# A change to a kernel

A Trainium2 kernel in Tile. Each change is traced through the code before it is run; then its result is given, and at the end why.

## The inputs

From the reference program:

~~~python
D_MODEL = 1024
BATCH = 1
SEQ = 2048
DEPTH = 2
HEAD_DIM = 64
N_HEADS = D_MODEL // HEAD_DIM
MEM_LEN = 256
MEM_HEADS = 4
SB_HEADS = (N_HEADS - MEM_HEADS) // 2
DIFF_HEADS = (N_HEADS - MEM_HEADS) // 2
DIFF_QK_DIM = HEAD_DIM // 2
DIFF_V_DIM = 2 * DIFF_QK_DIM
SWA_Q_HEADS = N_HEADS - MEM_HEADS
SWA_KV_HEADS = SWA_Q_HEADS // 4
SWA_GROUP = SWA_Q_HEADS // SWA_KV_HEADS
WINDOW = 128
BLOCK = 128
ROPE_THETA = 500000.0
ROPE_FRACTION = 4
MIX_WIDTH = N_HEADS * HEAD_DIM
DEEPNORM_ALPHA = (2 * DEPTH) ** 0.25
DEEPNORM_BETA = (8 * DEPTH) ** -0.25
LN_EPS = 1e-5
NEG_BIG = -1e30
N_EVEN = (DEPTH + 1) // 2
N_ODD = DEPTH // 2
EVEN_WIDTHS = (SB_HEADS * HEAD_DIM, SB_HEADS * HEAD_DIM, SB_HEADS * HEAD_DIM,
               DIFF_HEADS * 2 * DIFF_QK_DIM, DIFF_HEADS * 2 * DIFF_QK_DIM, DIFF_HEADS * DIFF_V_DIM,
               MEM_HEADS * HEAD_DIM, MIX_WIDTH)
EVEN_VALUE_SLOTS = (2, 5)
ODD_VALUE_SLOTS = (2,)
EVEN_IN = sum(EVEN_WIDTHS)
ODD_IN = sum(ODD_WIDTHS)
def setup_inputs(seed: int = 0) -> dict:
    key = jax.random.key(seed)
    ks = jax.random.split(key, 16)
    def nrm(k, shape, std):
        return std * jax.random.normal(k, shape, jnp.float32)
    fan = D_MODEL ** -0.5
    x = nrm(ks[0], (BATCH, SEQ, D_MODEL), 1.0)
    mem = nrm(ks[1], (BATCH, MEM_LEN, D_MODEL), 1.0)
    offsets = jax.random.randint(ks[2], (BATCH, 1), 0, 4096, dtype=jnp.int32)
    positions = offsets + jnp.arange(SEQ, dtype=jnp.int32)[None, :]
    memkv_scale = jnp.concatenate([jnp.ones((MEM_HEADS * HEAD_DIM,), jnp.float32),
                                   jnp.full((MEM_HEADS * HEAD_DIM,), DEEPNORM_BETA, jnp.float32)])
    out_std = MIX_WIDTH ** -0.5 * DEEPNORM_BETA
    return {
        'x': x,
        'mem': mem,
        'positions': positions,
        'w_in_even': nrm(ks[3], (N_EVEN, D_MODEL, EVEN_IN), fan) * _col_scale(EVEN_WIDTHS, EVEN_VALUE_SLOTS),
        'w_memkv_even': nrm(ks[4], (N_EVEN, D_MODEL, 2 * MEM_HEADS * HEAD_DIM), fan) * memkv_scale,
        'diff_lambda_even': nrm(ks[5], (N_EVEN, 4, DIFF_QK_DIM), 0.1),
        'diff_subln_even': 1.0 + nrm(ks[6], (N_EVEN, DIFF_V_DIM), 0.02),
        'w_out_even': nrm(ks[7], (N_EVEN, MIX_WIDTH, D_MODEL), out_std),
        'ln_g_even': 1.0 + nrm(ks[8], (N_EVEN, D_MODEL), 0.02),
        'ln_b_even': nrm(ks[9], (N_EVEN, D_MODEL), 0.02),
        'w_in_odd': nrm(ks[10], (N_ODD, D_MODEL, ODD_IN), fan) * _col_scale(ODD_WIDTHS, ODD_VALUE_SLOTS),
        'w_memkv_odd': nrm(ks[11], (N_ODD, D_MODEL, 2 * MEM_HEADS * HEAD_DIM), fan) * memkv_scale,
        'sinks_odd': nrm(ks[12], (N_ODD, SWA_Q_HEADS), 0.5),
        'w_out_odd': nrm(ks[13], (N_ODD, MIX_WIDTH, D_MODEL), out_std),
        'ln_g_odd': 1.0 + nrm(ks[14], (N_ODD, D_MODEL), 0.02),
        'ln_b_odd': nrm(ks[15], (N_ODD, D_MODEL), 0.02),
    }
def setup_inputs(seed=0):
    import zlib
    import numpy as np
    out = dict(_drawn_inputs(seed))
    spreads = {}
    factors = {'mem': 7.758,
     'w_memkv_even': 8.0,
     'diff_lambda_even': 8.0,
     'diff_subln_even': 8.0,
     'ln_g_even': 3.0,
     'ln_b_even': 2.848,
     'w_memkv_odd': 8.0,
     'sinks_odd': 64.0,
     'w_out_odd': 3.693,
     'ln_g_odd': 8.247,
     'ln_b_odd': 8.228}
    for name, (base, spread) in spreads.items():
        noise = np.random.default_rng([zlib.crc32(name.encode()), seed]).standard_normal(out[name].shape)
        drawn = base * np.exp(spread * noise) if base else spread * noise
        out[name] = jnp.asarray(drawn.astype(out[name].dtype))
    for name, factor in factors.items():
        out[name] = (out[name] * factor).astype(out[name].dtype)
    return out
~~~

## The kernel

This version passes the check below. Parts that the changes do not touch are left out, as marked.

~~~python
import math
from contextlib import ExitStack, contextmanager
import concourse.bass as bass
import concourse.tile as tile
from concourse import mybir
F32 = mybir.dt.float32
F32R = mybir.dt.float32r
BF16 = mybir.dt.bfloat16
I32 = mybir.dt.int32
AF = mybir.ActivationFunctionType
ALU = mybir.AluOpType
AX = mybir.AxisListType
S = 2048
D = 1024
P = 128
NB = S // P
TC = 512
NT = S // TC
NEG = -1e30
ALPHA = 4.0 ** 0.25
EPS = 1e-5
LAMBDA_INIT = 0.8 - 0.6 * math.exp(-0.3 * 0)
TWO_PI = 2.0 * math.pi
# ... lines 24 to 26 left out
MAGIC = 12582912.0
MIX = "VP"
EVAC_C = "AAAV"
FILL = 0.95
SHUF_D = [4, 5, 6, 7, 0, 1, 2, 3] + list(range(8, 32))
SHUF_S = [8, 9, 10, 11, 12, 13, 14, 15, 0, 1, 2, 3, 4, 5, 6, 7] + list(range(16, 32))
class Net:
    def __init__(self, ctx, tc, ins, out):
        self.tc = tc
        self.nc = tc.nc
        self.i = ins
        self.out = out
        self.sb = ctx.enter_context(tc.tile_pool(name="sb", bufs=1))
        self.dr = ctx.enter_context(tc.tile_pool(name="dr", bufs=1, space=bass.MemoryType.DRAM))
        self.n = 0
        self.turns = {}
    def nm(self, base):
        self.n += 1
        return f"{base}_{self.n}"
    @contextmanager
    def phase(self, bufs, banks):
        old = getattr(self, "state", None)
        with ExitStack() as ctx:
            pool = ctx.enter_context(self.tc.tile_pool(name=self.nm("ph"), bufs=1, reuse_waits="tile"))
            ps = ctx.enter_context(self.tc.tile_pool(name=self.nm("pp"), bufs=1, space=bass.MemoryType.PSUM, reuse_waits="tile"))
            self.state = ({**(old[0] if old else {}), **{k: (n, pool) for k, n in bufs.items()}}, {k: (n, ps) for k, n in banks.items()})
            yield
        self.state = old
    def t(self, tag, dt=F32, shape=None):
        width = {"big": 2048, "wo": 1024, "row": 2048, "xr": 2048, "ks": 2048, "ex": 2048,  "w": 1024, "w2": 2048, "rx": 1024, "gb": 1024, "kv": 2048, "cs": 1024, "vg": 1024}.get(tag, 512)
        n, pool = self.state[0][tag]
        return pool.tile([P, width] if shape is None else shape, dt, tag=tag, bufs=n, name=self.nm(tag))
    def psum(self, tag, shape=None):
        n, pool = self.state[1][tag]
        return pool.tile([P, 512] if shape is None else shape, F32, tag=tag, bufs=n, name=self.nm("ps" + tag))
    def tiny(self, w=8, dt=F32, tag="tiny", bufs=12):
        return self.sb.tile([P, w], dt, tag=tag, bufs=bufs, name=self.nm(tag))
    def dma(self, out, in_):
        out, in_ = (x.bitcast(F32) if x.dtype == F32R else x for x in (out, in_))
        self.nc.sync.dma_start(out, in_)
    def turn(self, key, pattern):
        k = self.turns.get(key, 0)
        self.turns[key] = k + 1
        return pattern[k % len(pattern)]
    def evac(self, out, in_, pattern="AV"):
        if self.turn(pattern, pattern) == "A":
            self.nc.scalar.copy(out, in_)
        else:
            self.nc.vector.tensor_copy(out, in_)
    def consts(self):
        nc, sb = self.nc, self.sb
        self.ident = sb.tile([P, P], F32, name="ident")
        self.dma(self.ident, self.i["consts"][0])
        self.identb = sb.tile([P, P], BF16, name="identb")
        nc.vector.tensor_copy(self.identb, self.ident)
        self.m_strict = sb.tile([P, P], BF16, name="m_strict")
        self.m_band = sb.tile([P, 2 * P], BF16, name="m_band")
        for k, dst in ((1, self.m_strict), (2, self.m_band[:, :P]), (3, self.m_band[:, P:])):
            t = self.t("c2")
            self.dma(t[:, :P], self.i["consts"][k])
            nc.vector.tensor_copy(dst, t[:, :P])
        self.m_causal = self.m_band[:, P:]
        self.freq = sb.tile([P, 2], F32, name="freq")
        self.dma(self.freq, self.i["freq"])
        self.halfpi = sb.tile([P, 1], F32, name="halfpi")
        nc.vector.memset(self.halfpi, math.pi / 2)
        self.zero = sb.tile([P, 1], F32, name="zero")
        nc.vector.memset(self.zero, 0.0)
        self.fold = sb.tile([P, 64], F32, name="fold")
        nc.vector.tensor_copy(self.fold, self.ident[:, :64])
        nc.vector.tensor_add(self.fold, self.fold, self.ident[:, 64:])
        self.mhalf = sb.tile([P, 8], F32, name="mhalf")
        nc.vector.memset(self.mhalf, -0.5)
        dl = self.t("c2")
        self.dma(dl[:, :128], self.i["dl"].partition_broadcast(P))
        pr = self.t("c2")[:, :64]
        dlv = dl[:, :128].rearrange("p (a b c) -> p a b c", a=2, b=2)
        nc.vector.tensor_mul(pr.rearrange("p (a c) -> p a c", a=2), dlv[:, :, 0, :], dlv[:, :, 1, :])
        sm = self.tiny(2)
        nc.vector.reduce_sum(sm, pr.rearrange("p (a c) -> p a c", a=2), axis=AX.X)
        ex = self.tiny(2)
        nc.scalar.activation(ex, sm, AF.Exp)
        self.nlam = sb.tile([P, 1], F32, name="nlam")
        nc.vector.tensor_sub(self.nlam, ex[:, 1:2], ex[:, 0:1])
        nc.vector.tensor_scalar_add(self.nlam, self.nlam, -LAMBDA_INIT)
        self.subg = sb.tile([P, 1], F32, name="subg")
        sg = self.tiny(1)
        for k in range(2):
            self.dma(sg[64 * k:64 * k + 64], self.i["subln"])
        nc.vector.tensor_scalar_mul(self.subg, sg, 1.0 - LAMBDA_INIT)
        self.sink = sb.tile([1, 12], F32, name="sink")
        self.dma(self.sink, self.i["sinks"].unsqueeze(0))
        self.ones = sb.tile([1, P], F32, name="ones")
        nc.vector.memset(self.ones, 1.0)
    def rope_tables(self, k, sink):
        nc = self.nc
        for t in range(NT):
            posi = self.t("c2", I32)
            self.dma(posi, self.i["pos"][t * TC:(t + 1) * TC].partition_broadcast(P))
            ang = self.t("c2")
            nc.vector.tensor_copy(ang, posi)
# ... lines 128 to 135 left out
            sink(t, n, ang)
    def wtile(self, src):
        nc = self.nc
        raw = self.t("w")
        self.dma(raw, src)
        hi = self.t("w", F32R)
        lo = self.t("w", F32R)
        nc.scalar.copy(hi, raw)
        nc.gpsimd.tensor_sub(lo, raw, hi.bitcast(F32))
        return (hi.rearrange("p (c f) -> p c f", c=8), lo.rearrange("p (c f) -> p c f", c=8))
    def split(self, raw, tag):
        nc = self.nc
        hi, lo = self.t(tag, F32R), self.t(tag, F32R)
        nc.scalar.copy(hi, raw)
        nc.vector.tensor_sub(lo, raw, hi.bitcast(F32))
        return hi, lo
    def load_x(self):
        self.xs = []
        for t in range(NT):
            row = []
            for h in range(2):
                raw = self.t("xr")
                self.dma(raw, self.i["xT"][t, h])
                row.append(self.split(raw, "big"))
            self.xs.append(row)
    def xpart(self, t, c, k, sl=slice(0, 512)):
        v = self.xs[t][c // 4][k].rearrange("p (c t) -> p c t", c=4)
        return v[:, c % 4, sl]
    def proj_t(self, w, t):
        ps = self.psum("mm")
        k = 0
        for c in range(8):
            for a, b in ((0, 0), (0, 1), (1, 0)):
                self.nc.tensor.matmul(ps, w[a][:, c, :], self.xpart(t, c, b), start=(k == 0), stop=(k == 23))
                k += 1
        return ps
    def spill_parts(self, ps, dst, t, scale=None):
        nc = self.nc
        hi = self.t("c2", F32R)
        lo = self.t("c2", F32R)
        if scale is None:
            nc.scalar.copy(hi, ps)
            nc.vector.tensor_sub(lo, ps, hi.bitcast(F32))
        else:
            nc.scalar.mul(hi, ps, scale)
            nc.vector.scalar_tensor_tensor(lo, ps, scale, hi.bitcast(F32), ALU.mult, ALU.subtract)
        self.dma(dst[0, :, t * TC:(t + 1) * TC], hi)
        self.dma(dst[1, :, t * TC:(t + 1) * TC], lo)
    def rope(self, ps, cs, sn, shuf, t):
        nc = self.nc
        sl = slice(t * TC, (t + 1) * TC)
        q = self.t("c2")
        nc.scalar.copy(q, ps)
        sw = self.t("c2")
        nc.vector.stream_shuffle(sw, q, shuf)
        nc.gpsimd.tensor_mul(q, q, cs[:, sl])
        nc.vector.tensor_mul(sw, sw, sn[:, sl])
        nc.vector.tensor_add(q, q, sw)
        return q
    def layer1_proj(self):
        nc, dr = self.nc, self.dr
        W = self.i["we"]
        self.load_x()
        self.rope2 = dr.tile([2, P, S], F32, name="rope2")
        self.sbq = [dr.tile([2, P, S], F32R, name=f"sbq{p}") for p in range(3)]
        self.sbk = [dr.tile([2, P, S], F32R, name=f"sbk{p}") for p in range(3)]
        self.dfq = [dr.tile([2, P, S], F32R, name=f"dfq{p}") for p in range(3)]
        self.dfk = [dr.tile([2, P, S], F32R, name=f"dfk{p}") for p in range(3)]
        self.om = dr.tile([2, P, S], F32, name="om")
        self.v1 = dr.tile([NB, P, 768], F32, name="v1")
        self.silu = [dr.tile([P, S], F32, name=f"silu{f}") for f in range(6)]
        self.m1 = dr.tile([8, P, S], F32, name="m1")
        side = self.memory()
        for p in range(3):
            for base, dst in ((0, self.sbq), (3, self.sbk)):
                w = self.wtile(W[base + p])
                for t in range(NT):
                    self.spill_parts(self.proj_t(w, t), dst[p], t)
                    if p or base:
                        next(side, None)
                        next(side, None)
        for _ in side:
            pass
        for g in range(3):
            self.values(g)
        cd, sd = self.t("xr"), self.t("xr")
        def sink_d(t, ab, ang):
            nc.scalar.activation(sd[:, t * TC:(t + 1) * TC], ang, AF.Sin)
            nc.scalar.activation(cd[:, t * TC:(t + 1) * TC], ab, AF.Sin, bias=self.halfpi, scale=-1.0)
        def sink_s(t, ab, ang):
            nc.scalar.activation(ang, ang, AF.Sin)
            nc.scalar.activation(ab, ab, AF.Sin, bias=self.halfpi, scale=-1.0)
            self.dma(self.rope2[0, :, t * TC:(t + 1) * TC], ab)
            self.dma(self.rope2[1, :, t * TC:(t + 1) * TC], ang)
        self.rope_tables(0, sink_d)
        self.rope_tables(1, sink_s)
        for p in range(3):
            for base, dst in ((9, self.dfq), (12, self.dfk)):
                w = self.wtile(W[base + p])
                for t in range(NT):
                    r = self.rope(self.proj_t(w, t), cd, sd, SHUF_D, t)
                    hi = self.t("c2", F32R)
                    lo = self.t("c2", F32R)
                    nc.scalar.copy(hi, r)
                    nc.gpsimd.tensor_sub(lo, r, hi.bitcast(F32))
                    self.dma(dst[p][0, :, t * TC:(t + 1) * TC], hi)
                    self.dma(dst[p][1, :, t * TC:(t + 1) * TC], lo)
        self.gates(W[20:28], self.silu, self.om, self.m1,
                   [(f, t) for f in range(6) for t in range(NT)] + [(f, t) for t in range(NT) for f in (6, 7)])
    def values(self, g):
        nc = self.nc
        wv = (self.t("xr", F32R, [P, 8, 256]), self.t("xr", F32R, [P, 8, 256]))
        for c in range(0, 8, 4):
            raw = self.t("w", F32, [P, 4, 256])
            self.dma(raw, self.i["wv"][g, :, c:c + 4, :])
            nc.scalar.copy(wv[0][:, c:c + 4, :], raw)
            nc.gpsimd.tensor_sub(wv[1][:, c:c + 4, :], raw, wv[0][:, c:c + 4, :].bitcast(F32))
        for b in range(NB):
            ps = self.psum("mm")
            k = 0
            for c in range(8):
                for x_, w_ in ((0, 0), (0, 1), (1, 0)):
                    lhs = self.xpart(b // 4, c, x_, slice((b % 4) * P, (b % 4 + 1) * P))
                    nc.tensor.matmul(ps[:, :256], lhs, wv[w_][:, c, :], start=(k == 0), stop=(k == 23))
                    k += 1
            v = self.t("c2")
            self.evac(v[:, :256], ps[:, :256])
            self.dma(self.v1[b, :, 256 * g:256 * g + 256], v[:, :256])
    def dup_parts(self, hi, lo, src, hh):
        nc = self.nc
        me, ot = slice(64 * hh, 64 * hh + 64), slice(64 - 64 * hh, 128 - 64 * hh)
        nc.scalar.copy(hi[me], src[me])
        nc.vector.tensor_sub(lo[me], src[me], hi[me].bitcast(F32))
        nc.scalar.copy(hi[ot], hi[me].bitcast(F32))
        nc.vector.tensor_copy(lo[ot], lo[me].bitcast(F32))
    def load_mem(self):
        raw = self.t("xr")
        self.dma(raw, self.i["memT"])
        return [x.rearrange("p (c t) -> p c t", c=8) for x in self.split(raw, "xr")]
    def memkv(self, W, parts):
        nc = self.nc
        mk = self.t("w2", F32R, [P, 4, 2, 256])
        mv = self.t("mv", F32, [P, 2, 256])
        for f in range(2):
            w = self.wtile(W[f])
            ps = self.psum("mm")
            k = 0
            for c in range(8):
                for a, b in ((0, 0), (0, 1), (1, 0)):
                    nc.tensor.matmul(ps[:, :256], w[a][:, c, :], parts[b][:, c, :], start=(k == 0), stop=(k == 23))
                    k += 1
            for hh in range(2):
                self.dup_parts(mk[:, 2 * f + hh, 0, :], mk[:, 2 * f + hh, 1, :], ps[:, :256], hh)
            yield
        for f in range(2):
            w = self.wtile(W[2 + f])
            for b in range(2):
                ps = self.psum("mm")
                k = 0
                for c in range(8):
                    for a, x_ in ((0, 0), (0, 1), (1, 0)):
                        nc.tensor.matmul(ps[:, :P], parts[x_][:, c, b * P:(b + 1) * P], w[a][:, c, :], start=(k == 0), stop=(k == 23))
                        k += 1
                nc.vector.tensor_copy(mv[:, b, f * P:(f + 1) * P], ps[:, :P])
            yield
        self.mkv = mk, mv
    def tblocks(self, blocks, pattern="AV"):
        ps = self.psum("tp")
        n = len(blocks)
        for j, b in enumerate(blocks):
            self.nc.tensor.transpose(ps[:, j * P:(j + 1) * P], b, self.ident)
        o = self.t("wT" if "wT" in self.state[0] else "c2")
        self.evac(o[:, :n * P], ps[:, :n * P], pattern)
        return o
    def softmax_pair(self, z, e, n0):
        nc = self.nc
        nmx = self.tiny(2)
        nc.vector.reduce_max(nmx, z[:, :, n0:], axis=AX.X, negate=True)
        s = self.tiny(2)
        for hh in range(2):
            nc.scalar.activation(e[:, hh, n0:], z[:, hh, n0:], AF.Exp, bias=nmx[:, hh:hh + 1], accum_out=s[:, hh:hh + 1])
        r = self.tiny(2)
        nc.vector.reciprocal(r, s)
        for hh in range(2):
            nc.vector.tensor_scalar_mul(e[:, hh, n0:], e[:, hh, n0:], r[:, hh:hh + 1])
    def mem_qb(self, qs, qcol, mk, mv, pv):
        nc = self.nc
        z = self.psum("z", [P, 2, 256])
        for hh in range(2):
            for k in range(2):
                nc.tensor.matmul(z[:, hh, :], qs[:, hh, qcol], mk[:, hh, k, :], start=(k == 0), stop=(k == 1))
        e = self.t("e" if "e" in self.state[0] else "c2", F32, [P, 2, 256])
        self.softmax_pair(z, e, 0)
        wT = self.tblocks([e[:, hh, b * P:(b + 1) * P] for hh in range(2) for b in range(2)])
        for b in range(2):
            for hh in range(2):
                nc.tensor.matmul(pv[64 * hh:64 * hh + 64, qcol], mv[:, b, 64 * hh:64 * hh + 64],
                                 wT[:, (2 * hh + b) * P:(2 * hh + b + 1) * P], start=(b == 0), stop=(b == 1))
    def load_qstack(self, src, t):
        qs = self.t("qs", F32R, [P, 2, 2, 512])
        for rep in range(2):
            for hh in range(2):
                self.dma(
                    qs[64 * rep:64 * rep + 64, hh, :, :],
                    src[:, 64 * hh:64 * hh + 64, t * TC:(t + 1) * TC].rearrange("k r t -> r k t"))
        return qs
    def stick_breaking(self):
        nc = self.nc
        for p in range(3):
            ks = []
            for hh in range(2):
                k_ = self.t("kv", F32R)
                for part in range(2):
                    self.dma(k_[64 * part:64 * part + 64], self.sbk[p][part, 64 * hh:64 * hh + 64, :])
                ks.append(k_)
            vp = self.t("kv", F32, [P, NB, P])
            self.dma(vp, self.v1[:, :, p * P:(p + 1) * P].rearrange("b k f -> k b f"))
            for t in range(NT - 1, -1, -1):
                qs = self.load_qstack(self.sbq[p], t)
                sl = self.load_silu(self.silu[p], t)
                pv = self.psum("pv")
                for qi in range(3, -1, -1):
                    qb = 4 * t + qi
                    qcol = slice(qi * P, (qi + 1) * P)
                    n = (qb + 1) * P
                    pr = [self.t("row") for _ in range(2)]
                    for hh in range(2):
                        nc.gpsimd.memset(pr[hh][:, n - 1:n], 1.0)
                    for c in range(qb // 4, -1, -1):
                        lo, hi = c * 512, min(n, c * 512 + 512)
                        m = hi - lo
                        ws = []
                        for hh in range(2):
                            z = self.psum("z")
                            diag = hi == n
                            for k in range(2):
                                nc.tensor.matmul(z[:, :m], qs[:, hh, k, qcol], ks[hh][:, lo:hi], start=(k == 0),
                                                 stop=(k == 1 and not diag))
                            if diag:
                                nc.tensor.matmul(z[:, m - P:m], self.identb, self.m_strict, start=False, stop=True)
                            w = self.t("wb")
                            nc.scalar.activation(w[:, :m], z[:, :m], AF.Sigmoid, scale=0.125)
                            nc.scalar.activation(z[:, :m], z[:, :m], AF.Sigmoid, scale=-0.125)
                            s0 = 1 if lo == 0 else 0
                            prr = pr[hh]
                            nc.vector.tensor_tensor_scan(
                                prr[:, lo + s0 - 1:hi - 1][:, ::-1], z[:, s0:m][:, ::-1], self.zero.to_broadcast([P, m - s0]),
                                prr[:, hi - 1:hi], ALU.mult, ALU.add)
                            eng = nc.gpsimd if self.turn("mul", "PPPPV") == "P" else nc.vector
                            eng.tensor_mul(w[:, :m], w[:, :m], prr[:, lo:hi])
                            ws.append(w)
                        wT = [self.tblocks([w[:, j * P:(j + 1) * P] for j in range(m // P)]) for w in ws]
                        for j in range(m // P):
                            blk = c * 4 + j
                            for hh in range(2):
                                nc.tensor.matmul(pv[64 * hh:64 * hh + 64, qcol], vp[:, blk, 64 * hh:64 * hh + 64],
                                                 wT[hh][:, j * P:(j + 1) * P],
                                                 start=(hi == n and j == 0), stop=(c == 0 and j == m // P - 1))
                mt = self.t("c2")
                nc.vector.tensor_mul(mt, pv, sl)
                self.dma(self.m1[p, :, t * TC:(t + 1) * TC], mt)
    def differential(self, filler):
        nc = self.nc
        scale = 32 ** -0.5
        for p in range(3):
# ... lines 401 to 408 left out
            for t in range(NT - 1, -1, -1):
# ... lines 410 to 416 left out
                for qi in range(3, -1, -1):
# ... lines 418 to 423 left out
                    for hc in range(4):
                        e = self.t("row")
                        mn = self.tiny(4, tag="mn", bufs=8)
                        for c in range(nch):
# ... lines 428 to 434 left out
                            nc.vector.tensor_scalar(e[:, lo:hi], z[:, :m], -scale, 3e38 if c == 0 else mn[:, c - 1:c],
                                                    ALU.mult, ALU.min, accum_out=mn[:, c:c + 1])
                        acc = s0[:, 2 * qi + hc // 2:2 * qi + hc // 2 + 1] if hc % 2 == 0 else s1[:, hc // 2:hc // 2 + 1]
                        nc.scalar.activation(e[:, :n], e[:, :n], AF.Exp, bias=mn[:, nch - 1:nch], scale=-1.0, accum_out=acc)
                        rows.append(e)
                    cf = self.tiny(2)
                    nc.vector.reciprocal(cf, s1)
                    nc.vector.scalar_tensor_tensor(cf, s0[:, 2 * qi:2 * qi + 2], self.nlam, cf, ALU.mult, ALU.mult)
                    for hh in range(2):
                        a, b = rows[2 * hh], rows[2 * hh + 1]
                        if self.turn("mix", MIX) == "V":
                            nc.vector.scalar_tensor_tensor(a[:, :n], b[:, :n], cf[:, hh:hh + 1], a[:, :n], ALU.mult, ALU.add)
                        else:
                            nc.gpsimd.tensor_mul(b[:, :n], b[:, :n], cf[:, hh:hh + 1].to_broadcast([P, n]))
                            nc.gpsimd.tensor_add(a[:, :n], a[:, :n], b[:, :n])
                    for c in range(nch):
# ... lines 451 to 453 left out
                        for j in range(nj):
                            blk = c * 4 + j
                            for hh in range(2):
                                nc.tensor.matmul(pv[64 * hh:64 * hh + 64, qcol], vp[:, blk, 64 * hh:64 * hh + 64],
                                                 wT[hh][:, j * P:(j + 1) * P],
                                                 start=(blk == 0), stop=(blk == qb))
                    filler(n)
                uT = self.t("c2")
                nc.scalar.copy(uT, pv)
                tp = self.psum("tp")
                for j in range(4):
                    nc.tensor.transpose(tp[:, j * P:(j + 1) * P], uT[:, j * P:(j + 1) * P], self.ident)
                sq = self.t("c2")
                nc.scalar.activation(sq, tp, AF.Square)
                v = self.tiny(8)
                nc.vector.reduce_sum(v, sq.rearrange("p (h d) -> p h d", d=64), axis=AX.X)
                t0 = self.tiny(8)
                nc.vector.scalar_tensor_tensor(t0, s0, EPS, s0, ALU.mult, ALU.mult)
                nc.vector.scalar_tensor_tensor(v, v, 1.0 / 64, t0, ALU.mult, ALU.add)
                nc.gpsimd.tensor_tensor(v, v, self.mhalf, ALU.pow)
                u = self.t("c2")
                nc.vector.tensor_mul(u.rearrange("p (h d) -> p h d", d=64), tp.rearrange("p (h d) -> p h d", d=64),
                                     v.unsqueeze(2).to_broadcast([P, 8, 64]))
                tb = self.psum("tp")
                for j in range(4):
                    nc.tensor.transpose(tb[:, j * P:(j + 1) * P], u[:, j * P:(j + 1) * P], self.ident)
                mt = self.t("c2")
                nc.vector.scalar_tensor_tensor(mt, tb, self.subg, sl, ALU.mult, ALU.mult)
                self.dma(self.m1[3 + p, :, t * TC:(t + 1) * TC], mt)
    def memory(self):
        parts = self.load_mem()
        for _ in self.memkv(self.i["wme"], parts):
            yield
        mk, mv = self.mkv
        def queries(f, t):
            if t == 0:
                self.mqw = self.wtile(self.i["we"][18 + f])
            q = self.t("c2")
            self.nc.scalar.mul(q, self.proj_t(self.mqw, t), 0.125)
            return f, t, self.qstack_from(q)
        todo = queries(0, 0)
        yield
        for f, t in [(f, t) for f in range(2) for t in range(NT)][1:] + [(None, None)]:
            ready = None
            if f is not None:
                ready = queries(f, t)
                yield
            f_, t_, qs = todo
            pv = self.psum("pv")
            for qi in range(4):
                self.mem_qb(qs, slice(qi * P, (qi + 1) * P), mk[:, 2 * f_:2 * f_ + 2], mv[:, :, f_ * P:(f_ + 1) * P], pv)
                if qi < 3:
                    yield
            o = self.t("c2")
            self.evac(o, pv)
            self.dma(self.om[f_, :, t_ * TC:(t_ + 1) * TC], o)
            yield
            todo = ready
        for _ in self.memkv(self.i["wmo"], parts):
            yield
        self.mk2 = self.dr.tile([P, 4, 2, 256], F32R, name="mk2")
        self.mv2 = self.dr.tile([P, 2, 256], F32, name="mv2")
        self.dma(self.mk2, self.mkv[0])
        self.dma(self.mv2, self.mkv[1])
    def load_wo(self, wsrc, tiles, tag, cols=slice(0, 1024)):
        w = []
        n = cols.stop - cols.start
        for c in tiles:
            raw = self.t("rx", F32, [P, n])
            self.dma(raw, wsrc[c, :, cols])
            wt = self.t(tag, F32R, [P, 2, n])
            self.nc.scalar.copy(wt[:, 0, :], raw)
            self.nc.gpsimd.tensor_sub(wt[:, 1, :], raw, wt[:, 0, :].bitcast(F32))
            w.append(wt)
        return w
    def m_block(self, msrc, spans, tb):
        n = sum(b - a for a, b in spans)
        m, mh, ml = self.t("mp", F32, [P, n, P]), self.t("mp", F32R, [P, n, P]), self.t("mp", F32R, [P, n, P])
        k = 0
        for a, b in spans:
            self.dma(m[:, k:k + b - a], msrc[a:b, :, tb * P:(tb + 1) * P].rearrange("f p t -> p f t"))
            k += b - a
        self.nc.scalar.copy(mh, m)
        self.nc.gpsimd.tensor_sub(ml, m, mh.bitcast(F32))
        return mh, ml
    def out_mm(self, mp, w, hs):
        ps = self.psum("mm")
        n = len(w)
        k = 0
        for c in range(n):
            for a, b in ((0, 0), (0, 1), (1, 0)):
                self.nc.tensor.matmul(ps, mp[a][:, c, :], w[c][:, b, hs], start=(k == 0), stop=(k == 3 * n - 1))
                k += 1
        return ps
    def out_part(self, w, msrc, spans, xres, dst, tb, cols):
        nc = self.nc
        mp = self.m_block(msrc, spans, tb)
        n = cols.stop - cols.start
        r = self.t("rx", F32, [P, n])
        self.dma(r, xres[tb, :, cols])
        nc.vector.scalar_tensor_tensor(r, r, ALPHA, self.out_mm(mp, w, slice(0, n)), ALU.mult, ALU.add)
        self.dma(dst[tb, :, cols], r)
    def out_proj(self, w, msrc, spans, res, alpha, lng, lnb, sink):
        nc = self.nc
        g, b = self.t("gb"), self.t("gb")
        self.dma(g, lng.partition_broadcast(P))
        self.dma(b, lnb.partition_broadcast(P))
        for tb in range(NB - 1, -1, -1):
            mp = self.m_block(msrc, spans, tb)
            r = self.t("rx")
            self.dma(r, res[tb])
            st = self.tiny(12, tag="st", bufs=2)
# ... lines 566 to 584 left out
    def x2_sink(self):
        nc = self.nc
        self.x2 = self.dr.tile([NB, P, D], F32, name="x2")
        self.xraw = {}
        def sink(tb, r):
            self.dma(self.x2[tb], r)
            t, q = tb // 4, tb % 4
            for h in range(2):
                if (t, h) not in self.xraw:
                    self.xraw[t, h] = self.t("ex" if (t, h) == (0, 1) else "big")
                raw = self.xraw[t, h].rearrange("p (c t) -> p c t", c=4)
                ps = self.psum("tp")
                for j in range(4):
                    nc.tensor.transpose(ps[:, j * P:(j + 1) * P], r[:, (4 * h + j) * P:(4 * h + j + 1) * P], self.ident)
                self.evac(raw[:, :, q * P:(q + 1) * P], ps.rearrange("p (c t) -> p c t", c=4))
        return sink
    def qstack_from(self, src):
        nc = self.nc
        qs = self.t("qs" if "qs" in self.state[0] else "w", F32R, [P, 2, 512])
        for hh in range(2):
            me, ot = slice(64 * hh, 64 * hh + 64), slice(64 - 64 * hh, 128 - 64 * hh)
            nc.scalar.copy(qs[me, hh, :], src[me])
            nc.gpsimd.tensor_sub(qs[ot, hh, :], src[me], qs[me, hh, :].bitcast(F32))
        return qs
# ... lines 609 to 611 left out
        cs = self.t("cs", F32, [P, 2, 512])
# ... lines 613 to 621 left out
    def load_silu(self, src, t):
        sl = self.t("sl")
        self.dma(sl, src[:, t * TC:(t + 1) * TC])
        return sl
    def swa_qb(self, qb, head, qs, qcol, ks, vg, pv):
        nc = self.nc
        n0 = P if qb == 0 else 0
        ns = P - 1 if qb == 0 else 0
        z = self.psum("z", [P, 2, 256])
        t, qi = qb // 4, qb % 4
# ... lines 632 to 637 left out
        for hh in range(2):
# ... lines 639 to 651 left out
        for i, b in enumerate(blocks):
            for hh in range(2):
                j = hh * nb + i
                nc.tensor.matmul(pv[64 * hh:64 * hh + 64, qcol], vg[(qb - 1 + b) // 4][:, (qb - 1 + b) % 4, :], wT[:, j * P:(j + 1) * P],
                                 start=(i == 0), stop=(i == nb - 1))
    def gates(self, W, dst, om=None, m1=None, order=None):
        nc = self.nc
        ws = {}
        for f, t in order or [(f, t) for f in range(8) for t in range(NT)]:
            if f not in ws:
                ws[f] = self.wtile(W[f])
            sl = slice(t * TC, (t + 1) * TC)
            ps = self.proj_t(ws[f], t)
            sg = self.t("c2")
            nc.scalar.activation(sg, ps, AF.Sigmoid)
            nc.vector.tensor_mul(sg, ps, sg)
            if om is not None and f >= 6:
                o = self.t("c2")
                self.dma(o, om[f - 6, :, sl])
                nc.vector.tensor_mul(sg, sg, o)
                self.dma(m1[f, :, sl], sg)
            else:
                self.dma(dst[f][:, sl], sg)
    def layer2(self):
        nc = self.nc
        W = self.i["wo"]
        kvs = {}
        wts = {}
        def kv(g, t):
            if t == 0:
                wts["kv"] = self.wtile(W[g])
                kvs[g] = ({}, {})
            ps = self.proj_t(wts["kv"], t)
            vt = self.t("c2")
            nc.vector.tensor_copy(vt[:64], ps[64:])
            r = self.rope2_chunk(ps, t, 1.0)
            ks = self.t("kc", F32R, [P, 2, 512])
            self.dup_parts(ks[:, 0, :], ks[:, 1, :], r, 0)
            tp = self.psum("tp")
            for j in range(4):
                nc.tensor.transpose(tp[:, j * 64:(j + 1) * 64], vt[:64, j * P:(j + 1) * P], self.ident[:64, :64])
            vg = self.t("vg", F32, [P, 4, 64])
            self.evac(vg, tp[:, :256].rearrange("p (j d) -> p j d", j=4))
            kvs[g][0][t], kvs[g][1][t] = ks, vg
        def prep(f, t):
            if t == 0:
                wts["q"] = self.wtile(W[3 + f])
            ps = self.proj_t(wts["q"], t)
            if f < 6:
                q = self.rope2_chunk(ps, t, 0.125)
            else:
                q = self.t("c2")
                nc.scalar.mul(q, ps, 0.125)
                if t == 0:
                    mk = self.t("kc", F32R, [P, 2, 2, 256])
                    mv = self.t("c2", F32, [P, 2, P])
                    self.dma(mk, self.mk2[:, 2 * (f - 6):2 * (f - 6) + 2])
                    self.dma(mv, self.mv2[:, :, (f - 6) * P:(f - 5) * P])
                    kvs[f] = (mk, mv)
            return f, t, self.qstack_from(q)
        def attend(f, t, qs):
            sl = self.load_silu(self.silu2[f], t)
            pv = self.psum("pv")
            for qi in range(4):
                qcol = slice(qi * P, (qi + 1) * P)
                if f < 6:
                    self.swa_qb(4 * t + qi, 2 * f, qs, qcol, *kvs[f // 2], pv)
                else:
                    self.mem_qb(qs, qcol, *kvs[f], pv)
            mt = self.t("c2")
            nc.vector.tensor_mul(mt, pv, sl)
            self.dma(self.m2[f, :, t * TC:(t + 1) * TC], mt)
        for t in range(NT):
            kv(0, t)
        todo = None
        for f in range(8):
            for t in range(NT):
                ready = prep(f, t)
                if todo is not None:
                    attend(*todo)
                    if todo[0] % 2 and todo[0] < 5 and todo[1]:
                        kv(todo[0] // 2 + 1, todo[1] - 1)
                todo = ready
            if f % 2 and f < 5:
                attend(*todo)
                todo = None
                for t in range(2, NT):
                    kv(f // 2 + 1, t)
        attend(*todo)
    def run(self):
        nc, dr, i = self.nc, self.dr, self.i
        with self.phase({"big": 16, "xr": 3, "w": 6, "c2": 9, "w2": 1, "mv": 1}, {"mm": 3, "z": 2, "tp": 2, "pv": 1}):
            self.consts()
            self.layer1_proj()
        with self.phase({"qs": 2, "kv": 6, "row": 5, "wb": 6, "wT": 6, "sl": 2, "c2": 2}, {"z": 4, "tp": 3, "pv": 1}):
            self.stick_breaking()
        self.rp = dr.tile([NB, P, D], F32, name="rp")
        with self.phase({"qs": 2, "kv": 6, "row": 10, "wT": 4, "sl": 1, "c2": 3, "wo": 5, "mp": 3, "rx": 2},
                        {"mm": 1, "z": 4, "tp": 2, "pv": 1}):
            left = [(h, tb) for h in range(2) for tb in range(NB)]
            wo = {}
            done = [0, 0]
            def filler(n):
                done[0] += n
                while left and done[0] * 32 >= done[1] * 3 * 136 * P * FILL:
                    done[1] += 1
                    h, tb = left.pop(0)
                    cols = slice(512 * h, 512 * h + 512)
                    if h not in wo:
                        wo[h] = self.load_wo(i["woute"], (0, 1, 2, 6, 7), "wo", cols)
                    self.out_part(wo[h], self.m1, ((0, 3), (6, 8)), i["x"], self.rp, tb, cols)
            self.differential(filler)
            assert not left
        self.silu2 = [dr.tile([P, S], F32, name=f"silu2_{f}") for f in range(8)]
        self.m2 = dr.tile([8, P, S], F32, name="m2")
        with self.phase({"big": 16}, {}):
            with self.phase({"ex": 1}, {}):
                with self.phase({"mp": 6, "rx": 6, "gb": 2}, {"mm": 4, "tp": 4}):
                    w = self.load_wo(i["woute"], (3, 4, 5), "big")
                    self.out_proj(w, self.m1, ((3, 6),), self.rp, None, i["ln_ge"], i["ln_be"], self.x2_sink())
                with self.phase({"w": 6, "c2": 6}, {"mm": 8}):
                    xs = {t: [self.split(self.xraw[t, h], "big") for h in range(2)] for t in range(NT - 1, -1, -1)}
                    self.xs = [xs[t] for t in range(NT)]
                    first = [(f, t) for t in range(NT - 1, -1, -1) for f in range(2)]
                    self.gates(i["wo"][11:19], self.silu2, order=first + [(f, t) for f in range(2, 8) for t in range(NT)])
            with self.phase({"kc": 5, "qs": 2, "w": 4, "vg": 5, "cs": 1, "sl": 1, "c2": 4, "e": 3, "wT": 3},
                            {"mm": 2, "z": 3, "tp": 2, "pv": 1}):
                self.layer2()
        with self.phase({"big": 8, "mp": 9, "rx": 5, "gb": 2}, {"mm": 8}):
            w = self.load_wo(i["wouto"], range(8), "big")
            self.out_proj(w, self.m2, ((0, 8),), self.x2, ALPHA, i["ln_go"], i["ln_bo"],
                          lambda tb, r: self.dma(self.out[tb], r))
def build(tc, ins, out):
    with ExitStack() as ctx:
        net = Net(ctx, tc, ins, out)
        net.run()
    return net
def layout(inputs):
    import numpy as np
    a = {k: np.asarray(v) for k, v in inputs.items()}
    def tiles(w):
        k, n = w.shape
        return np.ascontiguousarray(w.reshape(k // P, P, n // P, P).transpose(2, 1, 0, 3).reshape(n // P, P, -1))
    x = a["x"][0]
    we, wo = a["w_in_even"][0], a["w_in_odd"][0]
    cq, ck, cv, cm, cg = (wo[:, s:e] for s, e in ((0, 768), (768, 960), (960, 1152), (1152, 1408), (1408, 2432)))
    kv = np.concatenate([np.concatenate([ck[:, 64 * g:64 * g + 64], cv[:, 64 * g:64 * g + 64]], 1) for g in range(3)], 1)
    q, k = np.arange(P)[:, None], np.arange(P)[None, :]
    consts = np.stack([np.eye(P), np.where(k < q, 0.0, NEG), np.where(k > q, 0.0, NEG), np.where(k <= q, 0.0, NEG)]).astype(np.float32)
# ... lines 801 to 813 left out
        "we": tiles(we),
        "wv": np.ascontiguousarray(np.concatenate([we[:, 768:1152], we[:, 1920:2304]], 1).reshape(8, P, 3, 256).transpose(2, 1, 0, 3)),
        "wo": tiles(np.concatenate([kv, cq, cm, cg], 1)),
        "wme": tiles(a["w_memkv_even"][0]),
        "wmo": tiles(a["w_memkv_odd"][0]),
# ... lines 819 to 828 left out
def kernel(**inputs):
# ... lines 830 to 833 left out
    for name, arr in layout(inputs).items():
        arrays[f"in_{name}_dram"] = arr
        args[name] = nc.dram_tensor(f"in_{name}_dram", arr.shape, mybir.dt.from_np(arr.dtype), kind="ExternalInput").ap()
    out = nc.dram_tensor("out_0_dram", (NB, P, D), F32, kind="ExternalOutput").ap()
# ... lines 838 to 842 left out
~~~

## The check

Each version is built for the chip and then run in the instruction-level simulator with its race detector on. The run must end, and the outputs must be finite and agree with the reference within bounds. A version can fail by a data race, a semaphore race, a deadlock, NaN or inf, wrong values, a read of memory that it has not written, or a refusal by the build. The simulator fills memory that was never written with NaN and refuses most reads of bytes that still belong to an earlier tile. Tile gives a tile its slot at its first write; tiles of one tag take their slots in the order in which the code first writes them, while other ready work may be reordered; a deadlock over slots is found when the kernel is built.

## Change 1, to the kernel above

~~~diff
--- before.py
+++ after.py
@@ -150,13 +150,19 @@
         nc.vector.tensor_sub(lo, raw, hi.bitcast(F32))
         return hi, lo
     def load_x(self):
+        nc = self.nc
         self.xs = []
         for t in range(NT):
             row = []
             for h in range(2):
                 raw = self.t("xr")
-                self.dma(raw, self.i["xT"][t, h])
-                row.append(self.split(raw, "big"))
+                hi, lo = self.t("big", F32R), self.t("big", F32R)
+                n = 2048 if t else 512
+                for c in range(0, 2048, n):
+                    self.dma(raw[:, c:c + n], self.i["xT"][t, h, :, c:c + n])
+                    nc.scalar.copy(hi[:, c:c + n], raw[:, c:c + n])
+                    nc.vector.tensor_sub(lo[:, c:c + n], raw[:, c:c + n], hi[:, c:c + n].bitcast(F32))
+                row.append((hi, lo))
             self.xs.append(row)
     def xpart(self, t, c, k, sl=slice(0, 512)):
         v = self.xs[t][c // 4][k].rearrange("p (c t) -> p c t", c=4)
@@ -195,6 +201,7 @@
     def layer1_proj(self):
         nc, dr = self.nc, self.dr
         W = self.i["we"]
+        w0 = self.wtile(W[0])
         self.load_x()
         self.rope2 = dr.tile([2, P, S], F32, name="rope2")
         self.sbq = [dr.tile([2, P, S], F32R, name=f"sbq{p}") for p in range(3)]
@@ -205,19 +212,36 @@
         self.v1 = dr.tile([NB, P, 768], F32, name="v1")
         self.silu = [dr.tile([P, S], F32, name=f"silu{f}") for f in range(6)]
         self.m1 = dr.tile([8, P, S], F32, name="m1")
-        side = self.memory()
-        for p in range(3):
-            for base, dst in ((0, self.sbq), (3, self.sbk)):
-                w = self.wtile(W[base + p])
-                for t in range(NT):
-                    self.spill_parts(self.proj_t(w, t), dst[p], t)
-                    if p or base:
-                        next(side, None)
-                        next(side, None)
+        self.mq = dr.tile([2, NT, P, 2, TC], F32R, name="mq")
+        self.consts()
+        parts = self.load_mem()
+        kvs = self.memkv(self.i["wme"], parts)
+        side = None
+        for k, (row, dst) in enumerate([(0, self.sbq[0]), (3, self.sbk[0]), (18, 0), (19, 1), (1, self.sbq[1]), (4, self.sbk[1]),
+                                        (2, self.sbq[2]), (5, self.sbk[2])]):
+            w = w0 if k == 0 else self.wtile(W[row])
+            for t in range(NT):
+                ps = self.proj_t(w, t)
+                if row >= 18:
+                    q = self.t("c2")
+                    nc.scalar.mul(q, ps, 0.125)
+                    self.dma(self.mq[dst, t], self.qstack_from(q))
+                else:
+                    self.spill_parts(ps, dst, t)
+                if side is not None:
+                    next(side, None)
+            next(kvs)
+            if k == 3:
+                side = self.memory(*self.mkv)
+                kvs = self.memkv(self.i["wmo"], parts)
+        self.mk2 = dr.tile([P, 4, 2, 256], F32R, name="mk2")
+        self.mv2 = dr.tile([P, 2, 256], F32, name="mv2")
+        self.dma(self.mk2, self.mkv[0])
+        self.dma(self.mv2, self.mkv[1])
+        for g in range(3):
+            self.values(g, side)
         for _ in side:
             pass
-        for g in range(3):
-            self.values(g)
         cd, sd = self.t("xr"), self.t("xr")
         def sink_d(t, ab, ang):
             nc.scalar.activation(sd[:, t * TC:(t + 1) * TC], ang, AF.Sin)
@@ -242,7 +266,7 @@
                     self.dma(dst[p][1, :, t * TC:(t + 1) * TC], lo)
         self.gates(W[20:28], self.silu, self.om, self.m1,
                    [(f, t) for f in range(6) for t in range(NT)] + [(f, t) for t in range(NT) for f in (6, 7)])
-    def values(self, g):
+    def values(self, g, side):
         nc = self.nc
         wv = (self.t("xr", F32R, [P, 8, 256]), self.t("xr", F32R, [P, 8, 256]))
         for c in range(0, 8, 4):
@@ -261,6 +285,8 @@
             v = self.t("c2")
             self.evac(v[:, :256], ps[:, :256])
             self.dma(self.v1[b, :, 256 * g:256 * g + 256], v[:, :256])
+            if b % 3 == 2:
+                next(side, None)
     def dup_parts(self, hi, lo, src, hh):
         nc = self.nc
         me, ot = slice(64 * hh, 64 * hh + 64), slice(64 - 64 * hh, 128 - 64 * hh)
@@ -297,8 +323,9 @@
                         nc.tensor.matmul(ps[:, :P], parts[x_][:, c, b * P:(b + 1) * P], w[a][:, c, :], start=(k == 0), stop=(k == 23))
                         k += 1
                 nc.vector.tensor_copy(mv[:, b, f * P:(f + 1) * P], ps[:, :P])
+            if f == 1:
+                self.mkv = mk, mv
             yield
-        self.mkv = mk, mv
     def tblocks(self, blocks, pattern="AV"):
         ps = self.psum("tp")
         n = len(blocks)
@@ -480,41 +507,23 @@
                 mt = self.t("c2")
                 nc.vector.scalar_tensor_tensor(mt, tb, self.subg, sl, ALU.mult, ALU.mult)
                 self.dma(self.m1[3 + p, :, t * TC:(t + 1) * TC], mt)
-    def memory(self):
-        parts = self.load_mem()
-        for _ in self.memkv(self.i["wme"], parts):
-            yield
-        mk, mv = self.mkv
-        def queries(f, t):
-            if t == 0:
-                self.mqw = self.wtile(self.i["we"][18 + f])
-            q = self.t("c2")
-            self.nc.scalar.mul(q, self.proj_t(self.mqw, t), 0.125)
-            return f, t, self.qstack_from(q)
-        todo = queries(0, 0)
-        yield
-        for f, t in [(f, t) for f in range(2) for t in range(NT)][1:] + [(None, None)]:
-            ready = None
-            if f is not None:
-                ready = queries(f, t)
-                yield
-            f_, t_, qs = todo
+    def memory(self, mk, mv):
+        room = self.t("xr", F32R, [P, 2, 2, 512])
+        chunks = [(f, t) for f in range(2) for t in range(NT)]
+        def load(k):
+            self.dma(room[:, k % 2], self.mq[chunks[k][0], chunks[k][1]])
+        load(0)
+        for k, (f, t) in enumerate(chunks):
             pv = self.psum("pv")
             for qi in range(4):
-                self.mem_qb(qs, slice(qi * P, (qi + 1) * P), mk[:, 2 * f_:2 * f_ + 2], mv[:, :, f_ * P:(f_ + 1) * P], pv)
-                if qi < 3:
-                    yield
-            o = self.t("c2")
-            self.evac(o, pv)
-            self.dma(self.om[f_, :, t_ * TC:(t_ + 1) * TC], o)
-            yield
-            todo = ready
-        for _ in self.memkv(self.i["wmo"], parts):
-            yield
-        self.mk2 = self.dr.tile([P, 4, 2, 256], F32R, name="mk2")
-        self.mv2 = self.dr.tile([P, 2, 256], F32, name="mv2")
-        self.dma(self.mk2, self.mkv[0])
-        self.dma(self.mv2, self.mkv[1])
+                if qi == 1 and k < 7:
+                    load(k + 1)
+                self.mem_qb(room[:, k % 2], slice(qi * P, (qi + 1) * P), mk[:, 2 * f:2 * f + 2], mv[:, :, f * P:(f + 1) * P], pv)
+                if qi == 3:
+                    o = self.t("c2")
+                    self.evac(o, pv)
+                    self.dma(self.om[f, :, t * TC:(t + 1) * TC], o)
+                yield
     def load_wo(self, wsrc, tiles, tag, cols=slice(0, 1024)):
         w = []
         n = cols.stop - cols.start
@@ -741,7 +750,6 @@
     def run(self):
         nc, dr, i = self.nc, self.dr, self.i
         with self.phase({"big": 16, "xr": 3, "w": 6, "c2": 9, "w2": 1, "mv": 1}, {"mm": 3, "z": 2, "tp": 2, "pv": 1}):
-            self.consts()
             self.layer1_proj()
         with self.phase({"qs": 2, "kv": 6, "row": 5, "wb": 6, "wT": 6, "sl": 2, "c2": 2}, {"z": 4, "tp": 3, "pv": 1}):
             self.stick_breaking()
~~~

### Trace

1. Diff hunks in order.
 - `load_x`: chunked DMA and split for t = 0; tags xr (3) and big (16).
 - `layer1_proj` start: `w0 = self.wtile(W[0])` moved ahead of `load_x`; tag w.
 - `layer1_proj` body: new DRAM `mq`, `consts()` moved here, loop of 8 weight rows, generators `kvs` and `side` interleaved; tags w, c2, mm, xr, w2, mv.
 - `values`: takes `side`, steps it at b = 2, 5, 8, 11, 14.
 - `memkv`: `self.mkv` is set before the last yield.
 - `memory`: takes `mk, mv`, reads `mq` into `room` (tag xr), uses z, tp, pv, c2.
 - `run`: `consts()` call removed; phase counts unchanged.

2. `load_x`. For t = 0, n = 512 and c = 0, 512, 1024, 1536, which covers 2048 columns. For t ≥ 1, n = 2048, a single trip. `raw`, `hi` and `lo` are each fully written before `xpart` can read them. The copy is scalar SBUF to F32R; the subtraction is vector SBUF, the same operand kinds as `split`. big: 4 × 2 × 2 = 16 tiles for 16 slots. Eight raw xr tiles go through 3 slots, each released after its last subtraction. Nothing is left open here.

3. Does anything read a constant before `consts()`? `wtile` and `load_x` read none. The first user of `self.ident` is `tblocks`, reached from `mem_qb` at k = 4; `halfpi` is used in the sinks, later still. `consts()` runs before `load_mem()`, so the names exist and are written.

4. xr slots. `load_mem` takes raw, hi, lo: 3 slots, and raw is released after its split. `parts` holds two until the wmo generator's last matmul. `room` takes the third at `load(0)`, first trip of k = 4. `values` needs two, `wv[0]` and `wv[1]`, which can take those of `parts` once its last reader at k = 7 has run. The demand is exactly 3, provided that the wmo matmuls finish.

5. Shapes of the queries. `qstack_from(q)` gives a w tile `[P, 2, 512]` (no qs tag in this phase); `self.mq[dst, t]` is `[P, 2, TC]`. With dst = 0 and 1 for rows 18 and 19, all 8 chunks are written at k = 2 and 3. `load(k)` reads `mq[f, t]` in the order (0,0) … (1,3), all written earlier in program order. `room[:, k % 2]` is `[P, 2, 512]`, and `qs[:, hh, qcol]` matches the use in `mem_qb`. `load(k + 1)` targets the other half, whose readers belong to chunk k − 1; Tile tracks those accesses.

6. Generator counts. `memkv` yields 4 times. `next(kvs)` runs at k = 0, 1, 2, 3, so the fourth leaves `self.mkv` set and no StopIteration occurs. At k = 3 `side = self.memory(*self.mkv)` is created, and `kvs` is remade on `wmo`. It is stepped at k = 4, 5, 6, 7, again 4 times. `side` has 8 × 4 = 32 yields: 4 trips × 4 rows = 16 in the loop (chunks 0 to 3), then 15 in `values`, and the rest in `for _ in side`.

7. Does the second `memkv` get memory for its outputs? The lines are `mk = self.t("w2", F32R, [P, 4, 2, 256])` and `mv = self.t("mv", F32, [P, 2, 256])`, in a phase with `"w2": 1, "mv": 1`. The first pair lives on as arguments of `side`, which reads `mk[:, 2 * f:2 * f + 2]` and `mv[:, :, f * P:(f + 1) * P]` straight from SBUF in chunk 7 too. The old version ran `memkv(wmo)` only after the last chunk. Here its first write of the new mk (`dup_parts` at the end of k = 4) stands in the code after chunk 0 and before chunks 1 to 7. That write needs the only w2 slot, which is released after all accessors of the old mk, chunk 7 included.

8. Could the scheduler run chunks 1 to 7 first and so free the slot? Their own inputs (`mq`, old mk, old mv, ident) are ready. They also need slots: z, tp and pv are used by `side` alone in this stretch, but `e` and `wT` come from tag c2 ("e" and "wT" are not in this phase), shared with `spill_parts`. First writes of c2 come in code order, so the c2 tiles of k = 5, 6, 7 and of `values` must be written in their turn. Those are evacuations of mm tiles.

9. mm by hand, 3 slots:
 - End of k = 4: wmo f = 0 takes one mm tile. Its matmuls run, its reader `dup_parts` waits for w2. Held: 1.
 - k = 5: four projections pass through 2 slots, and their spills work. Chunk 1 can be done. Then wmo f = 1 takes an mm tile, read only into the same new mk. Held: 2.
 - k = 6: four projections pass through 1 slot; chunk 2 can be done. Then the value half, b = 0, takes an mm tile; its reader `nc.vector.tensor_copy(mv[:, b, ...], ps[:, :P])` needs the only mv slot, still owned by the old mv that chunks 3 to 7 read. Held: 3. b = 1 needs a fourth.
 - k = 7: `proj_t(w, 0)` stands behind b = 1 in tag mm and gets no slot. Its `hi` and `lo` in c2 are not written.
 
10. Consequence for `side`: the first `mem_qb` of chunk 3 comes after `spill_parts` of k = 7, t = 0. Its `e` is a c2 tile behind that hi and lo. So chunk 3 cannot write `e`, the old mv is still to be read, and chunks 4 to 7 stand further behind. The old mk is not released either.

11. The cycle closed: new mk and new mv wait for release of old mk and mv; that waits for chunks 3 to 7; their c2 tiles wait for the c2 tiles of k = 7; those wait for mm; and all three mm tiles wait to be copied into new mk and new mv. The 9 c2 slots do not matter, since order rather than number blocks them. Even if the mm queue had let k = 7 pass, `wv` in `values` would need an xr slot from `parts`, whose last wmo matmuls are held by the same mm tiles.

12. Remaining places. `self.mk2` and `self.mv2` are now written after the loop from `self.mkv`, set at the fourth wmo step, so names are right. w slots: w0 takes 3, the first wme `wtile` the other 3, and k = 1 follows the release of w0, with no stall. `self.zero` and `self.fold` are untouched in use. The `evac` turns shift, which moves engines only.

13. Weighing. The slot cycle follows from the counts `w2: 1`, `mv: 1`, `mm: 3` and the code order of first writes in c2 and mm, so no reordering of ready work avoids it, and it is met when the build allocates slots, before any simulation. No illegal operand or unwritten read was found ahead of it. The omitted lines (rope_tables, kernel and others) do not enter the stretch. The forecast is a deadlock found by the build.

Verdict before the run: it deadlocks (chance of passing: 3 in 100).

### Result

The version deadlocked.

~~~text
DeadlockException: Deadlock detected!
Tile w2_164_1180 (needed by I-1213, InstTensorCopy from kernel.py::293) is waiting for a slot of tag 'w2' of pool 'ph_1' (bufs=1); all of that tag's slots are held by w2_53_337.
Tile w_316_2038 (needed by I-2040, InstTensorTensor from kernel.py::144) is waiting for a slot of tag 'w' of pool 'ph_1' (bufs=6); all of that tag's slots are held by w_265_1740, w_266_1741, w_270_1798, w_271_1799, w_314_2035, w_315_2037.
Tile psmm_268_1770 (needed by I-1771, InstMatmult from kernel.py::323) is waiting for a slot of tag 'mm' of pool 'pp_2' (bufs=3); all of that tag's slots are held by psmm_169_1188, psmm_218_1466, psmm_267_1744.
Tile mv_165_1181 (needed by I-1769, InstTensorCopy from kernel.py::325) is waiting for a slot of tag 'mv' of pool 'ph_1' (bufs=1); all of that tag's slots are held by mv_54_338.
Tile psz_296_1949 (needed by I-1950, InstMatmult from kernel.py::353) is waiting for a slot of tag 'z' of pool 'pp_2' (bufs=2); all of that tag's slots are held by psz_276_1834, psz_286_1892.
If the tiles on a line above must be live at the same time, raise bufs= for their tag or give some of them another tag.
  line 846, in kernel: with tile.TileContext(nc, schedule_with_timeline_sim=True) as tc:
~~~

## Trying a fix

Steps 7, 9 and 11 found it. `w2_164_1180` (I-1213) waits for `w2_53_337`, `mv_165_1181` for `mv_54_338`. `psmm_169_1188`, `psmm_218_1466` and `psmm_267_1744` hold `mm`, so `psmm_268_1770` waits. The `wmo` results need storage that outlives no step.

~~~diff
--- before.py
+++ after.py
@@ -234,9 +234,7 @@
             if k == 3:
                 side = self.memory(*self.mkv)
-                kvs = self.memkv(self.i["wmo"], parts)
-        self.mk2 = dr.tile([P, 4, 2, 256], F32R, name="mk2")
-        self.mv2 = dr.tile([P, 2, 256], F32, name="mv2")
-        self.dma(self.mk2, self.mkv[0])
-        self.dma(self.mv2, self.mkv[1])
+                self.mk2 = dr.tile([P, 4, 2, 256], F32R, name="mk2")
+                self.mv2 = dr.tile([P, 2, 256], F32, name="mv2")
+                kvs = self.memkv(self.i["wmo"], parts, (self.mk2, self.mv2))
         for g in range(3):
             self.values(g, side)
@@ -299,8 +297,9 @@
         self.dma(raw, self.i["memT"])
         return [x.rearrange("p (c t) -> p c t", c=8) for x in self.split(raw, "xr")]
-    def memkv(self, W, parts):
-        nc = self.nc
-        mk = self.t("w2", F32R, [P, 4, 2, 256])
-        mv = self.t("mv", F32, [P, 2, 256])
+    def memkv(self, W, parts, out=None):
+        nc = self.nc
+        if out is None:
+            mk = self.t("w2", F32R, [P, 4, 2, 256])
+            mv = self.t("mv", F32, [P, 2, 256])
         for f in range(2):
             w = self.wtile(W[f])
@@ -312,8 +311,12 @@
                     k += 1
             for hh in range(2):
-                self.dup_parts(mk[:, 2 * f + hh, 0, :], mk[:, 2 * f + hh, 1, :], ps[:, :256], hh)
+                kp = mk[:, 2 * f + hh] if out is None else self.t("c2", F32R, [P, 2, 256])
+                self.dup_parts(kp[:, 0, :], kp[:, 1, :], ps[:, :256], hh)
+                if out is not None:
+                    self.dma(out[0][:, 2 * f + hh], kp)
             yield
         for f in range(2):
             w = self.wtile(W[2 + f])
+            vf = mv[:, :, f * P:(f + 1) * P] if out is None else self.t("c2", F32, [P, 2, P])
             for b in range(2):
                 ps = self.psum("mm")
@@ -323,6 +326,8 @@
                         nc.tensor.matmul(ps[:, :P], parts[x_][:, c, b * P:(b + 1) * P], w[a][:, c, :], start=(k == 0), stop=(k == 23))
                         k += 1
-                nc.vector.tensor_copy(mv[:, b, f * P:(f + 1) * P], ps[:, :P])
-            if f == 1:
+                nc.vector.tensor_copy(vf[:, b, :], ps[:, :P])
+            if out is not None:
+                self.dma(out[1][:, :, f * P:(f + 1) * P], vf)
+            elif f == 1:
                 self.mkv = mk, mv
             yield
~~~

Each `wmo` piece now passes through a short-lived `c2` tile to `mk2` or `mv2`, so tags `w2` and `mv` hold one tile each and `mm` drains. Walking the code in order, every tag finds a free slot, `xr` peaking at exactly 3. A key piece is 2 KiB, the size of a `c2` slot, so space does not grow. The remaining risk is a second fault in the moved parts, such as the `mq` round trip through `room`. Chance of passing: 88 in 100.

The patched version passed the check.

The run confirms that the build finds slots and that the outputs agree; the patched version was not run on a chip. The patch cures the fault: the six `wmo` pieces leave through `c2` tiles, and the interleaving stays. It gives up two whole-tile DMAs for six smaller ones, and the pieces now share `c2` with the spills. No run tested one hunk alone.

## Why change 1 failed

The deciding rule, from the check's text and the message: a tag's tiles are first written in code order, and a slot stays held until the last use of the tile in it.

The first kernel also had one slot each, but `memory` ran `memkv(self.i["wmo"], parts)` only after its last attention chunk, when nothing still had to read the first pair.

On a chip. The build stops while the instructions are being ordered, so no program exists and nothing reaches a chip.

The trace in hindsight. Steps 7 and 9 to 11 decided it and hold; the message shows three mm holders, as step 9 counted. Recounted: 32 yields, 16 stepped in the loop, 15 in `values`, 1 left.

Step 12 looked at w only for its first tiles, and no step foresaw the w or z waits; both are likely consequences. Step 10's ordering of `e` behind the k = 7 spills is not named in the message, but z held by psz_276_1834 and psz_286_1892 fits it. Step 11's case of a freer mm queue was not run. The failing run shows that scheduling did not run chunks 3 to 7 ahead to free the slots. No deciding step rested on left-out lines.

To carry over. When a change moves a generator's second set of results ahead of the last reader of the first set, check that the tag has a slot for both, or that every remaining reader of the first set can run while the first write of the second set waits, or send the second set out through other storage, as the patch does. To judge the second case, follow the PSUM tiles that wait to be copied into the new set through the code order of each shared tag.
